# A change to a kernel

A Trainium2 kernel in raw Bass. Each change is traced through the code before it is run; then its result is given, and at the end why.

## The inputs

From the reference program:

~~~python
D_MODEL = 2048
BATCH = 1
SEQ = 512
DEPTH = 1
DEC_BATCH = 1
DEC_SEQ = 32
PAST_LEN = 256
CHUNK = 64
N_META = 16
MIX_WIDTH = D_MODEL
HEAD_DIM = 128
ATTN_WIDTH = MIX_WIDTH // 2
CONV_WIDTH = MIX_WIDTH - ATTN_WIDTH
N_HEADS = ATTN_WIDTH // HEAD_DIM
CONV_GROUP = 128
CONV_K = 3
D_FF = ((8 * D_MODEL // 3 + 255) // 256) * 256
IN_WIDTH = 3 * ATTN_WIDTH + 3 * CONV_WIDTH
SPLITS = [ATTN_WIDTH, 2 * ATTN_WIDTH, 3 * ATTN_WIDTH, 3 * ATTN_WIDTH + CONV_WIDTH, 3 * ATTN_WIDTH + 2 * CONV_WIDTH]
Q_BLOCK = 128
EPS = 1e-6
SB_SCALE = HEAD_DIM ** -0.5
kernel_name = "hymba_stickbreak_shortconv_stream_step"
_drawn_inputs = setup_inputs
def setup_inputs(seed: int = 0) -> dict:
    key = jax.random.key(seed)
    ks = jax.random.split(key, 20)
    f32 = jnp.float32
    def nrm(k, shape, scale):
        return jax.random.normal(k, shape, f32) * scale
    def gain(k, shape):
        return 1.0 + 0.05 * jax.random.normal(k, shape, f32)
    return {
        "x_prompt": nrm(ks[0], (BATCH, SEQ, D_MODEL), 1.0),
        "x_sample": nrm(ks[1], (DEC_BATCH, DEC_SEQ, D_MODEL), 1.0),
        "cache_k": nrm(ks[2], (DEPTH, DEC_BATCH, PAST_LEN, N_HEADS, HEAD_DIM), 1.0),
        "cache_v": nrm(ks[3], (DEPTH, DEC_BATCH, PAST_LEN, N_HEADS, HEAD_DIM), 1.0),
        "state_conv": nrm(ks[4], (DEPTH, DEC_BATCH, CONV_K - 1, CONV_WIDTH), 1.0),
        "meta": nrm(ks[5], (N_META, D_MODEL), 1.0),
        "w_in": nrm(ks[6], (DEPTH, D_MODEL, IN_WIDTH), D_MODEL ** -0.5),
        "w_out": nrm(ks[7], (DEPTH, MIX_WIDTH, D_MODEL), MIX_WIDTH ** -0.5),
        "conv_w": nrm(ks[8], (DEPTH, CONV_K, CONV_WIDTH), CONV_K ** -0.5),
        "g_pre_mix": gain(ks[9], (DEPTH, D_MODEL)),
        "g_post_mix": gain(ks[10], (DEPTH, D_MODEL)),
        "g_attn_out": gain(ks[11], (DEPTH, ATTN_WIDTH)),
        "g_conv_out": gain(ks[12], (DEPTH, CONV_WIDTH)),
        "g_pre_ffn": gain(ks[13], (DEPTH, D_MODEL)),
        "g_post_ffn": gain(ks[14], (DEPTH, D_MODEL)),
        "w_gate": nrm(ks[15], (DEPTH, D_MODEL, D_FF), D_MODEL ** -0.5),
        "w_up": nrm(ks[16], (DEPTH, D_MODEL, D_FF), D_MODEL ** -0.5),
        "w_down": nrm(ks[17], (DEPTH, D_FF, D_MODEL), D_FF ** -0.5),
    }
def setup_inputs(seed=0):
    import zlib
    import numpy as np
    out = dict(_drawn_inputs(seed))
    spreads = {}
    factors = {}
    for name, (base, spread) in spreads.items():
        noise = np.random.default_rng([zlib.crc32(name.encode()), seed]).standard_normal(out[name].shape)
        drawn = base * np.exp(spread * noise) if base else spread * noise
        out[name] = __import__('jax').numpy.asarray(drawn.astype(out[name].dtype))
    for name, factor in factors.items():
        out[name] = (out[name] * factor).astype(out[name].dtype)
    return out
~~~

## The kernel

This version passes the check below. Parts that the changes do not touch are left out, as marked.

~~~python
from contextlib import ExitStack
import concourse.bass as bass
from concourse import mybir
F32 = mybir.dt.float32
F32R = mybir.dt.float32r
ALU = mybir.AluOpType
ACT = mybir.ActivationFunctionType
P = 128
EPS = 1e-6
def build_layer(nc, x_prompt, x_sample, cache_k, cache_v, state_conv, meta, w_in, w_out, conv_w,
                g_pre_mix, g_post_mix, g_attn_out, g_conv_out, g_pre_ffn, g_post_ffn,
                w_gate, w_up, w_down,
                y_prompt, y_sample, new_k_prompt, new_v_prompt, new_conv_prompt,
                new_k_sample, new_v_sample, new_conv_sample, h_scratch):
    D = x_prompt.shape[2]
    SEQ = x_prompt.shape[1]
    NMETA = meta.shape[0]
    TP = NMETA + SEQ
    TS = x_sample.shape[1]
    T = TP + TS
    HALF = T // 2
    LATE = slice(NMETA, T)
    LHALF = (T - NMETA) // 2
    KC = D // P
# ... lines 25 to 31 left out
    SCALE = float(P) ** -0.5
    assert ((T - NMETA) % 4, QB, TAIL, TS, PAST, HEADS, GROUPS) == (0, 4, 16, 32, 2 * P, 8, 8)
    TK = 8
    LEAD = 3
# ... lines 36 to 42 stand in the diff
    KH = KC // 2
    TH = (T - NMETA) // 2
    TL = 2 * TH
    FF = DFF // P
    STEPS = FF
    RING_T = 4
    B11, B21, T2, T3, T1, T4, B22 = range(7)
    A11, A12, S2, S3, S1, A22, S4 = range(7)
    KBS = [4, 4, 4, 4, 3, 3]
    NQ = KC // 4
    DSTEPS = NQ * len(KBS)
    ALL = STEPS + DSTEPS
    XD = 12
    assert 2 * sum(KBS) == FF and KH == 8 and TL == T - NMETA and max(KBS) == 4
# ... lines 57 to 72 left out
    with ExitStack() as ctx:
# ... lines 74 to 77 left out
        def sem(name):
            return ctx.enter_context(nc.semaphore(name))
# ... lines 80 to 88 left out
        w_hi = sb_at("w_hi", 71680, [P, SLOTS, TK * P], F32R)
        w_lo = sb_at("w_lo", 88064, [P, SLOTS, TK * P], F32R)
# ... lines 91 to 96 left out
        neg1_r = sb_at("neg1", 211648, [P, P], F32R)
# ... lines 98 to 124 left out
        XS_AT = {A11: 0, A12: 2, S2: 1, S3: 3, S1: 4, A22: 5, S4: 6}
        xs = [sb_at(f"xs{x}", 17408 * XS_AT[x], [P, 2, KH, TH], F32R) for x in range(7)]
# ... lines 127 to 134 left out
        t_hi = sb_at("t_hi", 137408, [P, RING_T, KH * P], F32R)
# ... lines 136 to 146 left out
        LASTC = KC - 4
        y_sq_last = sb_at("y_sq_last", 93568, [P, 4, TL])
        y_tok = sb_at("y_tok", 0, [P, QB + 1, D])
        rstd_tok = sq_sums[:, 0, :]
        y_sq = [sb_at(f"y_sq{j}", 87040 + j * TL * 4, [P, TL]) for j in range(2)]
# ... lines 152 to 162 left out
        RING = 8
        end = D + RING * T
        h_ring = misc[:, D:end].rearrange("p (s t) -> p s t", s=RING)
# ... lines 166 to 169 left out
        ps = ctx.enter_context(nc.psum_tensor("ps", [P, 8, 512], F32))
# ... lines 171 to 177 left out
        x_loaded = [[sem(f"x_loaded{j}_{h}") for h in range(3)] for j in range(QB + 1)]
# ... lines 179 to 183 left out
        x_turned = sem("x_turned")
        h_left = sem("h_left")
        h_right = sem("h_right")
        x_hi_ready = sem("x_hi_ready")
        x_ready = sem("x_ready")
# ... lines 189 to 191 left out
        h_stored = [sem(f"h_stored{j}") for j in range(RING)]
# ... lines 193 to 195 left out
        ms_log = sem("ms_log")
# ... lines 197 to 264 left out
        product_done = sem("product_done")
# ... lines 266 to 279 left out
        y_added = sem("y_added")
        h2_back_loaded = sem("h2_back_loaded")
        y_squared = sem("y_squared")
        y_sq_added = sem("y_sq_added")
        last_squared = sem("last_squared")
        last_added = sem("last_added")
# ... lines 286 to 295 left out
        def known(x):
            return isinstance(x, int)
# ... lines 298 to 310 left out
        def turned_bank(u, is_y):
            return ps[:, 1 + turn_no(u, is_y) % 7, :]
        block = ctx.enter_context(nc.Block())
        WIDER = 8
        def out_tile(phase, k):
            return 4 * phase[1] + k if phase[0] == 4 else -1
        def raw_slot(phase, k):
            if out_tile(phase, k) >= WIDER and k % 4 >= 2:
                return raw_more[:, (k % 2) * TK * P:(k % 2 + 1) * TK * P]
            return w_raw[:, (k % 2) * TK * P:(k % 2 + 1) * TK * P]
        def raw_loaded(phase, k):
            o = out_tile(phase, k)
            if o >= WIDER:
                in_place = (o - WIDER) // 4 + 1
                if k % 4 >= 2:
                    return out_loaded[k % 2], 16 * in_place
                return w_loaded[k % 2], 16 * (loads_of((4, WIDER // 4, T_OUT), k % 2 - 2) + in_place)
            return w_loaded[k % 2], 16 * loads_of(phase, k)
# ... lines 329 to 335 stand in the diff
            t = tile_no(phase, k)
            engine.wait_ge(hi_ready, t + 1)
            engine.tensor_tensor(w_lo[:, k % SLOTS, :], raw_slot(phase, k),
                                 w_hi[:, k % SLOTS, :].bitcast(F32), ALU.subtract).then_inc(lo_ready, 1)
        def multiply(slot, nk, width, col, x_hi, x_lo, x_at, out, ks, first, last):
            half = out.shape[2]
            token = T - 2 * half
            hi = w_hi[:, slot, :].rearrange("p (k n) -> p k n", k=nk)
            lo = w_lo[:, slot, :].rearrange("p (k n) -> p k n", k=nk)
            for k in ks:
                for w, x, begins, ends in ((hi, x_hi, first and k == 0, False), (hi, x_lo, False, False),
                                           (lo, x_hi, False, last and k == nk - 1)):
# ... lines 348 to 352 left out
        w_in_v = w_in[0].rearrange("(k p) n -> p k n", p=P)
        w_out_v = w_out[0].rearrange("(k p) n -> p k n", p=P)
        gate_up = [w[0].rearrange("(k p) n -> p k n", p=P) for w in (w_gate, w_up)]
# ... lines 356 to 370 stand in the diff
            if step == 0:
                return (panels[0], panel_loaded[0], 16) if half == 0 else (second_panel, second_loaded, 16)
            if step == 1:
                return panels[half], panel_loaded[half], (2 - half) * 16
            load = 2 * step + half
            slot = (load - 2) % 3
            return panels[slot], panel_loaded[slot], 16 * ((load - 2) // 3 + 1 + (slot == 0))
# ... lines 378 to 391 left out
        def raw_tile(i):
            step, q = step_of(i)
            if q == T2:
                return t2_of(step)
            half, n = {B11: (0, 0), T1: (0, 0), T3: (0, 1), B21: (1, 0), T4: (1, 0), B22: (1, 1)}[q]
            return block_of_weights(step, half, n)
# ... lines 398 to 403 stand in the diff
        def down_banks(d, q):
            pair = {"a": 3 * (d % 2), "c": 1, "b": 2}["acababa"[q]]
            return ps[:, 2 * pair:2 * pair + 2, 0:TH]
# ... lines 407 to 409 left out
        def _(sp):
# ... lines 411 to 420 left out
            def load(phase, k, src):
                t = tile_no(phase, k)
                o = out_tile(phase, k)
                if o >= WIDER + 4:
                    sp.wait_ge(lo_ready, t - 3)
                elif o >= WIDER + 2:
                    sp.wait_ge(n1_ready, HEADS + GROUPS)
                elif not known(t) or t >= 2:
                    sp.wait_ge(lo_ready, t - 1)
                dst = raw_slot(phase, k).rearrange("p (k n) -> p k n", k=src.shape[-2])
                sp.dma_start(dst, src).then_inc(raw_loaded(phase, k)[0], 16)
            def load_pair(p, bases):
                phase = (PAIR_T, p, 0)
# ... lines 434 to 453 left out
            for c in range(KC):
# ... lines 455 to 457 left out
                sp.wait_ge(h_right, c + 1)
                sp.dma_start(h_scr[:, c, :], h_ring[:, c % RING, :]).then_inc(h_stored[c % RING], 16)
# ... lines 460 to 465 left out
            def load_out(q):
                at_col = q % (KC // 2) * 2 * P
                for k in range(4):
                    load((4, q, T_OUT), k, w_out_v[:, TK * (k % 2):TK * (k % 2 + 1),
                                                   at_col + k // 2 * P:at_col + (k // 2 + 1) * P])
# ... lines 471 to 477 left out
            for j in range(RING):
                sp.wait_ge(h_stored[j], 16 * (KC // RING))
            for q in range(2, KC):
                load_out(q)
                if q < 6:
# ... lines 483 to 489 stand in the diff
                    src = gate_up[step % 2][:, KH * half:KH * (half + 1), step // 2 * 2 * P:(step // 2 + 1) * 2 * P]
                else:
                    b, m = (step - STEPS) // NQ, (step - STEPS) % NQ
# ... lines 493 to 501 left out
            for step in range(1, ALL):
                if step == 1:
                    sp.wait_ge(tile_lo, ring(0, T1) + 1)
                elif step > 2:
# ... lines 506 to 510 left out
                else:
                    sp.wait_ge(tile_lo, ring(step - 1, T1) + 1)
# ... lines 513 to 517 left out
                if step == ALL - NQ + 1:
                    sp.wait_ge(product_done, 7 * (ALL - NQ))
# ... lines 520 to 528 left out
        def _(pe):
            acts = (act_hi, act_lo)
            halves_of_tile = (list(range(TK // 2)), list(range(TK // 2, TK)))
            def chunk(phase, k, no, points, late=False):
# ... lines 533 to 535 left out
                for half in range(2):
                    pe.wait_ge(lo_ready, tile_no(phase, k + half) + 1)
# ... lines 538 to 547 left out
            for c in range(KC + 3):
                if c < KC:
                    if c >= 3:
                        pe.wait_ge(h_left, c - 2)
                        pe.wait_ge(h_right, c - 2)
# ... lines 553 to 559 left out
                    mm.then_inc(x_turned, 1)
# ... lines 561 to 563 left out
                if c >= 3:
                    k = c - 3
                    if k % TK == 0:
                        pe.wait_ge(lo_ready, k // TK + 1)
                    pe.wait_ge(x_ready, k + 1)
                    mm = multiply(k // TK, TK, P, 0, act_hi, act_lo, k // TK * TK, acc[0], [k % TK],
                                  k < TK, k >= TK)
                    if k % TK == TK - 1:
                        mm.then_inc((first_used, chunk_done)[k // TK], 1)
            pe.wait_ge(h_left, KC)
            pe.wait_ge(h_right, KC)
            def input_sums():
                pe.wait_ge(diag_ready, 1)
                for j in range(QB + 1):
                    n = P if j < QB else TAIL + TS
                    mm = nc.tensor.matmul((bank_a, bank_b)[j // 4][:, j % 4 * P:j % 4 * P + n], neg1[0:n, :],
                                          buf_e[0:n, j * P:j * P + n], start=j % 4 == 0, stop=True,
                                          skip_group_check=True)
# ... lines 582 to 593 left out
            def scores(a):
# ... lines 595 to 608 left out
                into(bank_b[0:TS, BNN - B1:BTT - B1], kT[:, TP:T], qT[:, TP:T]).then_inc(z_ready, 1)
# ... lines 610 to 649 left out
            def norm_main(n, *bank_free):
# ... lines 651 to 653 left out
                into(bank_d, neg1_r[:, :], sq_lo).then_inc(n1_ready, 1)
            def norm_ends(n, bank=None):
                if bank is None:
                    pe.wait_ge(n1_log, n + 1)
                    bank = bank_d
# ... lines 659 to 744 left out
            def out_part(e, half, ks):
                t, n = e // KC, e % KC
                slot = (2 * e + half) % SLOTS
                hi, lo = (w[:, slot, :].rearrange("p (k n) -> p k n", k=TK) for w in (w_hi, w_lo))
# ... lines 749 to 766 left out
            for c in range(KC + lag):
                for e, k in ((0, c), (1, c - lag)):
                    if not 0 <= k < KC:
                        continue
                    if k % TK == 0:
                        pe.wait_ge(lo_ready, T_OUT + 2 * e + k // TK + 1)
                    if e == 0:
                        pe.wait_ge(*mix_chunk(c))
                    out_part(e, k // TK, [k % TK])
                if c == 6:
                    last_norm_and_rows()
            for e in range(2, 2 * KC):
# ... lines 779 to 782 left out
                for half in range(2):
                    pe.wait_ge(lo_ready, T_OUT + 2 * e + half + 1)
                    out_part(e, half, list(range(TK)))
                if e == KC:
                    out_sums(0)
                if e == KC + 9:
                    pe.wait_ge(h2_summed, 4)
                    nc.tensor.matmul(ps[:, 5, 0:TH], neg1[:, :], h2_sq[0][:, 0, :], start=True, stop=True)\
                        .then_inc(ms_ready, 1)
            out_sums(1)
            def pre_product(k):
                step, q = k // 2, k % 2
# ... lines 795 to 801 stand in the diff
                                              start=c == 0 and w is hi and part == 0, stop=c == KH - 1 and w is lo,
                                              skip_group_check=True)
                mm.then_inc(product_done, 1)
            def h2_sums(g):
                pe.wait_ge(h2_squared, 4 + g + 1)
                for c in range(4 * g, 4 * g + 4):
# ... lines 808 to 816 stand in the diff
                pre_product(k)
            for g in range(2):
                h2_sums(g)
# ... lines 820 to 831 stand in the diff
                    for w, part in ((hi, 0), (hi, 1), (lo, 0)):
                        mm = nc.tensor.matmul(out, w[:, k, :], xs[x][:, part, k, :],
                                              start=begins and k == 0 and w is hi and part == 0,
                                              stop=k == KH - 1 and w is lo, skip_group_check=True)
                mm.then_inc(product_done, 1)
            xs_needed = {A11: 1, A12: 3, S2: 5, S3: 6, S1: 7, A22: 4, S4: 8}
# ... lines 838 to 844 stand in the diff
                    if step == 0:
                        pe.wait_ge(xs_lo, xs_needed[q])
                    if q == B11 and step >= 2:
                        pe.wait_ge(*((silu_made, 4 * j), (c12_up, j))[step % 2])
                    if q == B21 and step >= 2:
# ... lines 850 to 854 left out
                    if q == T1:
# ... lines 856 to 860 left out
                    product(step_bank(step, "acababa"[q]), i, q, q in (B11, B21, T3), True)
            for d in range(DSTEPS):
                b, m = d // NQ, d % NQ
                for q in range(7):
# ... lines 865 to 881 left out
                    if in_y > 0:
                        pe.wait_ge(y_added, in_y)
                    hi, lo = tile_of(t_hi, i), tile_of(t_lo, i)
# ... lines 885 to 891 left out
                    mm.then_inc(product_done, 1)
            def token_sums(x, begins=False, ends=False):
                for j in range(QB + 1):
                    n = rows_of(j)
                    mm = nc.tensor.matmul(ps[0:n, 0, j:j + 1], x[:, j * P:j * P + n], neg1[:, 0:1],
                                          start=begins and j == 0, stop=ends, skip_group_check=True)
                return mm
# ... lines 899 to 914 left out
            pe.wait_ge(y_added, 7 * (DSTEPS - 1) + 2)
            for u in range(3):
                turn_unit(u, 0)
# ... lines 918 to 928 stand in the diff
                if u + 3 < UNITS:
                    turn_unit(u + 3, 0)
        @block.scalar
        def _(act):
            A = nc.scalar.activation
# ... lines 934 to 949 left out
            def make_rstd(r):
                act.wait_ge(ms_ready, r + 1)
                if r:
                    out = rstd[:, tokens_of((r - 1) // 2)]
                    A(out, ps[:, 3 + r, 0:TH], ACT.Ln, scale=-1.0 / D, bias=eps[:, 0:1]).then_inc(ms_log, 1)
                else:
                    out = rstd[:, 0:T]
                    A(out[:, 0:MAIN], bank_a[:, 0:MAIN], ACT.Ln, scale=-1.0 / D, bias=eps[:, 0:1])
                    A(out[:, MAIN:T], bank_b[:, 0:T - MAIN], ACT.Ln, scale=-1.0 / D, bias=eps[:, 0:1])\
                        .then_inc(ms_log, 1)
                act.wait_ge(ms_log, r + 1)
                A(out, out, ACT.Exp, scale=-0.5).then_inc(rstd_ready, 1)
# ... lines 962 to 967 left out
            def norm_finish(n, bank=bank_d):
# ... lines 969 to 972 left out
                A(buf_e[:, LATE], buf_e[:, LATE], ACT.Exp, scale=-0.5).then_inc(norm_ready, 1)
# ... lines 974 to 981 left out
            def soft_finish(a):
                act.wait_ge(abs_ready, a + 1)
                A(soft, soft, ACT.Exp, scale=-1.0).then_inc(exp_ready, 1)
                act.wait_ge(exp_ready, a + 1)
                A(soft, soft, ACT.Ln, bias=1.0).then_inc(log_ready, 1)
            def softplus_high(a):
                act.wait_ge(sp_ready, a + 1)
                A(sp_hi, relu, ACT.Copy).then_inc(sp_hi_ready, 1)
# ... lines 990 to 994 left out
            def square_mix(src, n, ready):
# ... lines 996 to 998 left out
                A(buf_e[:, LATE], src[:, LATE], ACT.Square).then_inc(sq_ready, 1)
                act.wait_ge(sq_ready, n + 1)
                A(sq_hi, buf_e[:, NMETA:TP], ACT.Copy).then_inc(sq_hi_ready, 1)
            def square_row(src, out, made, added_up, c):
                if not known(c) or c > 1:
# ... lines 1004 to 1006 left out
                A(out, src, ACT.Square).then_inc(made, 1)
            for at_col, rows in ((C_STATE, state_conv[0, 0]), (C_CONVW, conv_w[0]),
# ... lines 1009 to 1012 left out
                act.dma_start(col_rows[at_col:at_col + rows.shape[0], :], rows).then_inc(cols_loaded, 16)
            def square_x(h, j):
# ... lines 1015 to 1019 left out
                    act.wait_ge(x_squared, k - 1)
                A(squares_out[0:n, k % 2, :],
                  x_tok[j][0:n, h * D // 2:(h + 1) * D // 2], ACT.Square,
# ... lines 1023 to 1041 stand in the diff
                act.wait_ge(h_right, c + 1)
                A(act_hi[:, c, :], h_ring[:, s, :], ACT.Copy, scale=cols[:, C_PREMIX + c:C_PREMIX + c + 1])\
                    .then_inc(x_hi_ready, 1)
                if c % 2:
                    square_x(c // 2 // (QB + 1), c // 2 % (QB + 1))
                if c in (6, 12):
                    round_weights((PAIR_T, 0, 0), c // 6)
            for j in range(KC // 2 - QB - 1, QB + 1):
                square_x(1, j)
            def head(p, u, i, has_attention, has_norm):
                a, n = i - 1, i - 2
                for s in range(6):
# ... lines 1054 to 1057 left out
                    round_weights((PAIR_T, p, 0), 6 * u + s + LEAD)
                    if s == 0:
                        if has_attention:
                            act.wait_ge(kc_turned, i)
                        else:
                            act.wait_ge(x_squared, 2 * (QB + 1))
                            for j in range(RING):
                                act.wait_ge(h_stored[j], 16 * (KC // RING))
# ... lines 1066 to 1155 left out
            def x_high(x, src, *ready, k=0, n=KH):
                act.wait_ge(*ready)
                nc.scalar.copy(xs[x][:, 0, k:k + n, :], src).then_inc(xs_hi, 1)
            def square_stream(t, g):
                act.wait_ge(h2_made, 4 * t + g + 1)
                h = x_block(4 * g, 4, t)
                A(h2_sq[t][:, 4 * g:4 * g + 4, :], h, ACT.Square).then_inc(h2_squared, 1)
                act.dma_start(h_scr[:, 4 * g:4 * g + 4, tokens_of(t)], h).then_inc(h2_stored, 16)
            act.wait_ge(mixed, end)
            for e in range(2 * KC):
# ... lines 1166 to 1168 left out
                for half in range(2):
                    ahead = 2 * e + half + LEAD
                    if 2 * e + half >= 2 and e < 2 * KC - 1:
                        round_weights((4, ahead // 4, T_OUT), ahead % 4)
# ... lines 1173 to 1177 left out
                A(squares[n % 2][:, t * TH:(t + 1) * TH], ps[:, n % 4, 0:TH], ACT.Square).then_inc(sq_made, 1)
# ... lines 1179 to 1185 left out
                if e == KC + 11:
                    x_high(A11, x_block(0, KH // 2, 0), x_normed, 2, n=KH // 2)
                if e == KC + 12:
# ... lines 1189 to 1200 stand in the diff
                    act.wait_ge(t_made, 4 * step + {T1: 1, T2: 2, T3: 3, T4: 4}[q])
# ... lines 1202 to 1207 stand in the diff
                tile_high(ring(0, q))
            make_rstd(4)
            act.wait_ge(product_done, PRE)
            x_high(A22, x_block(KH, KH, 1), x_normed, 8)
            x_high(S2, s2_raw[:, :, :], s_made, 2)
            def silu(block, ready):
                act.wait_ge(*ready)
                A(block, block, ACT.Silu).then_inc(silu_made, 1)
            def finish_gate(step, j):
                silu(quarter(gate, 1, 0), (c21_made, step + 1))
                act.wait_ge(product_done, products_by(step, B22))
                A(quarter(gate, 0, 1), step_bank(step, "a"), ACT.Silu).then_inc(silu_made, 1)
            def copy_out(out, step, q, letter, made):
                act.wait_ge(product_done, products_by(step, q))
# ... lines 1222 to 1226 left out
                A(out[step % 2][:, :], step_bank(step, letter), ACT.Copy).then_inc(made, 1)
# ... lines 1228 to 1239 left out
            def load_hidden_after(step, q):
# ... lines 1241 to 1245 left out
                for i in first:
                    act.wait_ge(product_done, 7 * LAST + i // 2 + 1)
                    load_hidden(i)
                d = step - STEPS
                if d >= 0 and d % NQ == NQ - 1 and 0 <= q < 7:
                    i = d // NQ * 7 + q + XD
                    if i < 7 * len(KBS):
                        act.wait_ge(product_done, 7 * step + q + 1)
                        load_hidden(i)
            for step in range(STEPS):
# ... lines 1256 to 1263 left out
                if step:
                    tile_high(ring(step, T1))
# ... lines 1266 to 1274 left out
                load_hidden_after(step, 2)
                if step == 0:
                    act.wait_ge(tile_lo, ring(0, B22) + 1)
# ... lines 1278 to 1287 stand in the diff
                    silu(quarter(gate, 1, 1), (c22_made, step + 1))
                tile_high(ring(step + 1, T2))
            def scale_chunk(c):
                A(y_of(c), y_of(c), ACT.Copy, scale=cols[:, C_POSTFFN + c:C_POSTFFN + c + 1]).then_inc(y_scaled, 1)
            def square_chunks(d, n):
                for c in (4 * (d % NQ) + 2 * n, 4 * (d % NQ) + 2 * n + 1):
                    act.wait_ge(y_added, 7 * d + 6 + n)
                    square_row(y_of(c), y_sq[c % 2][:, :], y_squared, y_sq_added, c)
                    act.wait_ge(y_squared, c + 1)
                    scale_chunk(c)
            for d in range(DSTEPS):
# ... lines 1299 to 1312 left out
            act.wait_ge(y_added, 7 * DSTEPS - 2)
            A(y_sq_last[:, 2:4, tokens[1]], last[:, 2:4, tokens[1]], ACT.Square).then_inc(last_squared, 1)
            for c in (LASTC, LASTC + 1):
                act.wait_ge(y_added, 7 * DSTEPS - 1)
                square_row(y_of(c), y_sq[c % 2][:, :], y_squared, y_sq_added, c)
                act.wait_ge(y_squared, c + 1)
                scale_chunk(c)
            act.wait_ge(y_added, 7 * DSTEPS)
            A(y_sq_last[:, 2:4, tokens[0]], last[:, 2:4, tokens[0]], ACT.Square).then_inc(last_squared, 1)
# ... lines 1322 to 1324 left out
            def copy_h(u):
# ... lines 1326 to 1328 left out
                A(y_tok[0:n, j, 4 * P * g:4 * P * (g + 1)], turned_bank(u, 0)[0:n, :], ACT.Copy).then_inc(h_copied, 1)
            copy_h(0)
            act.wait_ge(ms_ready, 6)
            A(rstd_tok, ps[:, 0, 0:QB + 1], ACT.Ln, scale=-1.0 / D, bias=eps[:, 0:1]).then_inc(ms_log, 1)
            act.wait_ge(ms_log, 6)
            A(rstd_tok, rstd_tok, ACT.Exp, scale=-0.5).then_inc(rstd_ready, 1)
# ... lines 1335 to 1337 left out
        def _(dve):
# ... lines 1339 to 1367 left out
            def softplus(a):
                dve.wait_ge(log_ready, a + 1)
                V.tensor_tensor(relu, relu, soft, ALU.add).then_inc(sp_made, 1)
# ... lines 1371 to 1373 left out
            def outputs(a):
                dve.wait_ge(o_ready, a + 1)
                V.tensor_copy(buf_g[:, NMETA:TP], bank_d)
                V.tensor_copy(buf_g[:, TP:T], bank_c[:, 0:TS]).then_inc(o_copied, 1)
# ... lines 1378 to 1393 left out
            def conv_input(no, par, g):
# ... lines 1395 to 1399 left out
                V.tensor_tensor(uext[:, 4 + TP:4 + T], acc[par][:, 1, TP - HALF:HALF], kT[:, TP:T],
# ... lines 1401 to 1405 left out
                V.tensor_copy(ulast[:, 2:4, bass.ds(g, 1)], uext[:, 2 + T:4 + T].unsqueeze(2))\
# ... lines 1407 to 1409 left out
            def copy_left(c):
                dve.wait_ge(x_turned, c + 1)
                if c >= RING:
# ... lines 1413 to 1418 stand in the diff
            rest_of_weights((PAIR_T, 0, 0), 0)
            dve.wait_ge(cols_ready, 1)
            for c in range(KC):
                s = c % RING
# ... lines 1423 to 1425 left out
                V.scalar_tensor_tensor(out=act_lo[:, c, :], in0=h_ring[:, s, :], scalar=column(C_PREMIX + c),
                                       in1=act_hi[:, c, :].bitcast(F32), op0=ALU.mult,
                                       op1=ALU.subtract).then_inc(x_ready, 1)
            dve.wait_ge(lo_ready, LEAD)
            for j in range(RING):
                dve.wait_ge(h_stored[j], 16 * (KC // RING))
            def diagonals():
                dve.wait_ge(x_squared, 2 * (QB + 1))
                V.tensor_tensor(sq_sums[:, 0, :], sq_sums[:, 0, :], sq_sums[:, 1, :], ALU.add)\
# ... lines 1435 to 1484 left out
            def group(p, u, i, first_pair=False):
                last, g, no = HEADS - 1, i - HEADS, 3 * i
                begins = first_pair and u == 0
                for s in range(6):
# ... lines 1489 to 1507 left out
                    if s == 3:
                        copy_chunk(no + 1, (3 * u + 1) % 2, kT)
                        dve.wait_ge(chunk_copied, no + 2)
                        V.tensor_tensor(kT[:, 0:T], kT[:, 0:T], rstd[:, :], ALU.mult).then_inc(c_scaled, 1)
# ... lines 1512 to 1560 left out
            def add_mix(t, g):
# ... lines 1562 to 1564 left out
                V.tensor_tensor(h, h, wide_c[:, 4 * g:4 * g + 4, tokens_of(t)], ALU.add).then_inc(h2_made, 1)
            def fold_squares(level):
# ... lines 1567 to 1569 left out
                V.tensor_tensor(x[:, 0:n, :], x[:, 0:n, :], x[:, n:2 * n, :], ALU.add).then_inc(h2_summed, 1)
# ... lines 1571 to 1582 left out
            for e in range(2 * KC):
                t, n = e // KC, e % KC
                for half in range(2):
                    ahead = 2 * e + half + LEAD
# ... lines 1587 to 1611 left out
                    normalize(0, 12, 4)
                if e == KC + 12:
                    x_rest(A11, 1, x_block(0, 0, 0, KH // 2), n=KH // 2)
                if e == KC + 13:
# ... lines 1616 to 1622 stand in the diff
                V.tensor_tensor(tile_of(t_lo, i), raw_tile(i), tile_of(t_hi, i).bitcast(F32), ALU.subtract)\
                    .then_inc(tile_lo, 1)
            def combine(step, q):
# ... lines 1626 to 1632 stand in the diff
                    dve.wait_ge(t_made, 4 * step + 1)
                if q == T4:
                    dve.wait_ge(t_made, 4 * step + 2)
                out, x, y = {T1: (b11, b12, b11), T2: (t2, b22, b11), T3: (b12, b22, b12), T4: (b21, b21, t2)}[q]
                V.tensor_tensor(out, x, y, ALU.subtract).then_inc(t_made, 1)
            a11, a21 = (x_block(0, t) for t in range(2))
            a12, a22 = (x_block(KH, t) for t in range(2))
            for g in range(-1, 4):
                if g + 1 < 4:
# ... lines 1642 to 1647 stand in the diff
            combine(0, T4)
            for q in (T2, T3, T1):
                tile_rest(ring(0, q))
# ... lines 1651 to 1655 left out
            V.tensor_tensor(s1_raw[:, :, :], a21, a22, ALU.add).then_inc(s_made, 1)
            dve.wait_ge(product_done, PRE)
# ... lines 1658 to 1665 left out
            def c11(step):
                dve.wait_ge(product_done, products_by(step, B21))
# ... lines 1668 to 1672 left out
            def c22(step):
                dve.wait_ge(product_done, products_by(step, T1))
# ... lines 1675 to 1677 left out
            def c21(step):
                dve.wait_ge(product_done, products_by(step, T4))
# ... lines 1680 to 1682 left out
            def times_gate(step):
                dve.wait_ge(product_done, products_by(step, B22))
# ... lines 1685 to 1699 left out
            def hidden_sums(j):
                dve.wait_ge(hid_made, j + 1)
                V.tensor_tensor(s1, d21, d22, ALU.add).then_inc(hid_summed, 1)
# ... lines 1703 to 1712 left out
            for step in range(STEPS):
# ... lines 1714 to 1723 left out
                if step:
                    tile_rest(ring(step, T1))
# ... lines 1726 to 1735 left out
                    hidden_rest(step // 2 - 1)
                tile_rest(ring(step, B22))
                if step == 0:
# ... lines 1739 to 1750 stand in the diff
                tile_rest(ring(step + 1, T2))
            def take_down(d, q):
                t, n, before = {B11: (0, 0, None), B21: (0, 0, B11), T2: (1, 0, None), T3: (1, 1, None),
                                T1: (1, 1, T3), T4: (1, 0, T2), B22: (0, 1, None)}[q]
                c = 4 * (d % NQ) + 2 * n
                y = y_parts[c // KH][:, c % KH:c % KH + 2, t * TH:(t + 1) * TH]
                dve.wait_ge(product_done, 7 * (STEPS + d) + q + 1)
                if d == KH // 4 and q == B11:
                    dve.wait_ge(hid_stored, 32 * (FF // 2))
                if before is not None:
                    dve.wait_ge(y_added, 7 * d + before + 1)
                elif d >= NQ:
                    dve.wait_ge(y_added, 7 * (d - NQ) + 7)
                if before is None and d < NQ:
                    V.tensor_copy(y, down_banks(d, q)).then_inc(y_added, 1)
                else:
                    V.tensor_tensor(y, down_banks(d, q), y, ALU.add).then_inc(y_added, 1)
            for d in range(DSTEPS):
# ... lines 1769 to 1772 left out
                if d == DSTEPS - 1:
                    dve.wait_ge(y_added, 7 * d)
                    V.memset(ps[:, 0, 0:QB + 1], 0.0).then_inc(sums_clear, 1)
# ... lines 1776 to 1793 left out
                if more:
                    tile_rest(ring(step + 1, B11))
                    combine(step + 1, T1)
                take_down(d, T1)
                if more:
                    combine(step + 1, T2)
                    tile_rest(ring(step + 1, B21))
                take_down(d, T4)
                if more:
# ... lines 1803 to 1810 stand in the diff
                n, f = rows_of(j), slice(4 * P * g, 4 * P * (g + 1))
                dve.wait_ge(h_copied, u + 1)
                dve.wait_ge(y_turned, u + 1)
                V.scalar_tensor_tensor(out=y_tok[0:n, j, f], in0=turned_bank(u, 1)[0:n, :], scalar=rstd_tok[0:n, j:j + 1],
                                       in1=y_tok[0:n, j, f], op0=ALU.mult, op1=ALU.add).then_inc(y_made, 1)
        def add_square(pool, total, square, made, added_up, c):
# ... lines 1817 to 1819 left out
            else:
                pool.wait_ge(added_up, c)
                ins = nc.gpsimd.tensor_tensor(total, total, square, ALU.add)
            ins.then_inc(added_up, 1)
        @block.gpsimd
        def _(pool):
# ... lines 1826 to 1868 left out
def kernel(**inputs):
# ... lines 1870 to 1877 left out
    _, seq, d = inputs["x_prompt"].shape
    _, ts, _ = inputs["x_sample"].shape
    tp = inputs["meta"].shape[0] + seq
    depth, _, _, heads, hd = inputs["cache_k"].shape
# ... lines 1882 to 1890 left out
~~~

## The check

Each version is built for the chip and then run in the instruction-level simulator with its race detector on. The run must end, and the outputs must be finite and agree with the reference within bounds. A version can fail by a data race, a semaphore race, a deadlock, NaN or inf, wrong values, a read of memory that it has not written, or a refusal by the build. The simulator fills memory that was never written with NaN and refuses most reads of bytes that still belong to an earlier tile.

## Change 1, to the kernel above

~~~diff
--- before.py
+++ after.py
@@ -36,7 +36,7 @@
     SLOTS = 4
     PAIR_T = 12
     IN_T = PAIR_T * (HEADS + GROUPS) // 2
-    OUT_T = 4 * KC + 4
+    OUT_T = 4 * KC + 6
     CH_OUT = IN_T // 2
     T_OUT = IN_T
     T_FF = IN_T + OUT_T
@@ -329,7 +329,9 @@
         def round_weights(phase, k):
             t = tile_no(phase, k)
             nc.scalar.wait_ge(*raw_loaded(phase, k))
-            if not known(t) or t >= SLOTS:
+            if out_tile(phase, k) >= 4 * KC + SLOTS:
+                nc.scalar.wait_ge(product_done, k - SLOTS + 1)
+            elif not known(t) or t >= SLOTS:
                 nc.scalar.wait_ge(*tile_used(phase, k - SLOTS))
             nc.scalar.copy(w_hi[:, k % SLOTS, :], raw_slot(phase, k)).then_inc(hi_ready, 1)
         def rest_of_weights(phase, k, engine=nc.vector):
@@ -356,15 +358,16 @@
         w_down_v = w_down[0].rearrange("(j h p) n -> p h j n", h=2, p=P)
         LAST = STEPS - 1
         first_pair = [sum(KBS[:b]) for b in range(len(KBS) + 1)]
-        PRE = 4
+        EARLY = 3
+        PRE = 2 * EARLY
         def products_by(step, q):
-            if step == 1 and q <= B21:
-                return q + 3
-            return 7 * step + q + (3 if step == 0 and q > B21 else 1)
+            if step < EARLY:
+                return 2 * step + q + 1 if q <= B21 else PRE + 5 * step + q - 1
+            return 7 * step + q + 1
         def ring(step, q):
-            return 7 * step + q - (2 if step == 0 else PRE)
+            return 5 * step + q - 2 if step < EARLY else 7 * step + q - PRE
         def step_of(i):
-            return (0, i + 2) if i < 5 else divmod(i + PRE, 7)
+            return (i // 5, i % 5 + 2) if i < 5 * EARLY else divmod(i + PRE, 7)
         def tokens_of(t):
             return slice(NMETA + t * TH, NMETA + (t + 1) * TH)
         def panel_of(step, half):
@@ -398,6 +401,8 @@
         def tile_of(tiles, i):
             return in_tile(tiles[:, i % RING_T, :], step_of(i)[0])
         def step_bank(step, letter):
+            if step == EARLY - 1 and letter != "b":
+                return ps[:, 3 if letter == "a" else 7, 0:TH]
             return ps[:, 4 * (step % 2) + "acb".index(letter), 0:TH]
         def quarter(buf, t, n):
             return buf[:, ((1, 2), (0, 3))[t][n], :]
@@ -483,7 +488,8 @@
                     c0 = 4 * (q - 2)
                     sp.dma_start(resid[:, c0:c0 + 4, :], h_scr[:, c0:c0 + 4, :]).then_inc(h_loaded, 16)
             for k in range(PRE):
-                load((4, KC, T_OUT), k, gate_up[k // 2][:, TK * (k % 2):TK * (k % 2 + 1), 0:P])
+                at_col = k // 4 * 2 * P
+                load((4, KC, T_OUT), k, gate_up[k // 2 % 2][:, TK * (k % 2):TK * (k % 2 + 1), at_col:at_col + P])
             def load_panel(step, half):
                 _, loaded, _ = panel_of(step, half)
                 if step < STEPS:
@@ -795,7 +801,7 @@
                 pe.wait_ge(lo_ready, T_OUT + 4 * KC + k + 1)
                 pe.wait_ge(xs_lo, 3 if q else 2)
                 pe.wait_ge(out_copied, 2 * KC)
-                hi, lo = (w[:, k, :].rearrange("p (k n) -> p k n", k=TK) for w in (w_hi, w_lo))
+                hi, lo = (w[:, k % SLOTS, :].rearrange("p (k n) -> p k n", k=TK) for w in (w_hi, w_lo))
                 for c in range(KH):
                     for w, part in ((hi, 0), (hi, 1), (lo, 0)):
                         mm = nc.tensor.matmul(step_bank(step, "ac"[q]), w[:, c, :], xs[q][:, part, c, :],
@@ -808,9 +814,13 @@
                     mm = nc.tensor.matmul(ps[:, 7, 0:TH], neg1[:, :], h2_sq[1][:, c, :], start=c == 0, stop=c == KC - 1)
                 if g == 3:
                     mm.then_inc(ms_ready, 1)
-            def keep_busy(n):
+            def keep_busy(n, bank):
                 for _ in range(n):
-                    nc.tensor.matmul(ps[:, 3, 0:TH], neg1_r[:, :], xs[A11][:, 0, 0, :], start=True, stop=True,
+                    nc.tensor.matmul(ps[:, bank, 0:TH], neg1_r[:, :], xs[A11][:, 0, 0, :], start=True, stop=True,
+                                     skip_group_check=True)
+            def keep_busy_last(n):
+                for _ in range(n):
+                    nc.tensor.matmul(ps[:, 5, 0:2 * P], neg1_r[:, :], t_hi[:, 0, 0:2 * P], start=True, stop=True,
                                      skip_group_check=True)
             pe.wait_ge(ms_log, 3)
             for k in range(3):
@@ -820,12 +830,14 @@
             pre_product(3)
             for g in range(2, 4):
                 h2_sums(g)
-            keep_busy(36)
+            pre_product(4)
+            pe.wait_ge(ms_log, 5)
+            pre_product(5)
             pe.wait_ge(rstd_ready, 5)
-            keep_busy(68)
+            keep_busy(48, 2)
             for ready, n in (((s_made, 1), 18), ((s_made, 2), 16), ((xs_lo, 4), 16), ((s_made, 3), 15)):
                 pe.wait_ge(*ready)
-                keep_busy(n)
+                keep_busy(n, 2)
             def product(out, i, x, begins, ends):
                 hi, lo = tile_of(t_hi, i), tile_of(t_lo, i)
                 for k in range(KH):
@@ -838,7 +850,7 @@
             for step in range(STEPS):
                 j = step // 2
                 for q in range(7):
-                    if step < 2 and q <= B21:
+                    if step < EARLY and q <= B21:
                         continue
                     i = ring(step, q)
                     pe.wait_ge(tile_lo, i + 1)
@@ -918,11 +930,11 @@
             pe.wait_ge(sums_clear, 1)
             pe.wait_ge(y_sq_added, LASTC)
             token_sums(y_sq_sum, begins=True)
-            for c in (LASTC, LASTC + 1):
-                pe.wait_ge(y_squared, c + 1)
-                token_sums(y_sq[c % 2])
-            pe.wait_ge(last_added, 1)
+            pe.wait_ge(y_added, 7 * DSTEPS - 1)
+            keep_busy_last(8)
+            pe.wait_ge(last_added, 3)
             token_sums(y_sq_last[:, 3, :], ends=True).then_inc(ms_ready, 1)
+            keep_busy_last(6)
             pe.wait_ge(y_added, 7 * DSTEPS)
             for u in range(UNITS):
                 turn_unit(u, 1)
@@ -1023,19 +1035,9 @@
                   accum_out=sq_sums[0:n, h, j:j + 1]).then_inc(x_squared, 1)
             act.wait_ge(const_ready, 4)
             A(rstd[:, 0:1], eps[:, 0:1], ACT.Copy)
-            def copy_right(c):
-                act.wait_ge(x_turned, c + 1)
-                if c >= RING:
-                    act.wait_ge(h_stored[c % RING], 16 * (c // RING))
-                    act.wait_ge(x_ready, c - RING + 1)
-                A(h_ring[:, c % RING, 3 * P:T], ps[:, 3 + 2 * (c % 3), 0:T - 3 * P], ACT.Copy)\
-                    .then_inc(h_right, 1)
-            copy_right(0)
             round_weights((PAIR_T, 0, 0), 0)
             for c in range(KC):
                 s = c % RING
-                if c + 1 < KC:
-                    copy_right(c + 1)
                 if c == 0:
                     act.wait_ge(cols_ready, 1)
                 act.wait_ge(h_left, c + 1)
@@ -1189,12 +1191,12 @@
                     x_high(A11, x_block(KH // 2, KH // 2, 0), x_normed, 2, k=KH // 2, n=KH // 2)
                 if e == KC + 13:
                     x_high(A12, x_block(KH, KH, 0), x_normed, 4)
-            for ahead in range(4 * KC + LEAD - 2, OUT_T):
+            for ahead in range(4 * KC + LEAD - 2, 4 * KC + SLOTS):
                 round_weights((4, ahead // 4, T_OUT), ahead % 4)
             def tile_high(i):
                 step, q = step_of(i)
                 if i >= RING_T:
-                    act.wait_ge(product_done, i + 1)
+                    act.wait_ge(product_done, i - RING_T + PRE + 1)
                 if q in (B11, B21):
                     act.wait_ge(*panel_of(step, q)[1:])
                 elif q != B22:
@@ -1202,6 +1204,8 @@
                 nc.scalar.copy(tile_of(t_hi, i), raw_tile(i)).then_inc(tile_hi, 1)
             make_rstd(3)
             for g in range(4):
+                if g < PRE - SLOTS:
+                    round_weights((4, KC, T_OUT), SLOTS + g)
                 square_stream(1, g)
             load_log_table(2)
             for q in (T2, T3, T1):
@@ -1278,10 +1282,10 @@
                     act.wait_ge(xs_lo, 7)
                     x_high(S4, x_block(KH, KH, 0), s_made, 4)
                 copy_out(m7, step, T3, "b", m7_copied)
-                if step:
+                if step + 1 >= EARLY:
                     tile_high(ring(step + 1, B11))
                 load_hidden_after(step, 3)
-                if step:
+                if step + 1 >= EARLY:
                     tile_high(ring(step + 1, B21))
                 if is_gate:
                     silu(quarter(gate, 0, 0), (c11_made, step + 1))
@@ -1413,6 +1417,8 @@
                     dve.wait_ge(h_stored[c % RING], 16 * (c // RING))
                 V.tensor_copy(h_ring[:, c % RING, 0:3 * P], ps[:, 2 + 2 * (c % 3), 0:3 * P])\
                     .then_inc(h_left, 1)
+                V.tensor_copy(h_ring[:, c % RING, 3 * P:T], ps[:, 3 + 2 * (c % 3), 0:T - 3 * P])\
+                    .then_inc(h_right, 1)
             copy_left(0)
             dve.wait_ge(cols_turned, 1)
             V.tensor_copy(cols[:, :], bank_d[:, 0:NCOL]).then_inc(cols_ready, 1)
@@ -1616,7 +1622,7 @@
                     x_rest(A11, 2, x_block(0, 0, KH // 2, KH // 2), k=KH // 2, n=KH // 2)
                 if e == KC + 14:
                     x_rest(A12, 3, x_block(KH, 0))
-            for ahead in range(4 * KC + LEAD - 2, OUT_T):
+            for ahead in range(4 * KC + LEAD - 2, 4 * KC + SLOTS):
                 rest_of_weights((4, ahead // 4, T_OUT), ahead % 4)
             def tile_rest(i):
                 dve.wait_ge(tile_hi, i + 1)
@@ -1626,7 +1632,7 @@
                 b11, b12 = (block_of_weights(step, 0, n) for n in range(2))
                 b21, b22 = (block_of_weights(step, 1, n) for n in range(2))
                 t2 = t2_of(step)
-                if q == T1 and step < 2:
+                if q == T1 and step < EARLY:
                     dve.wait_ge(*panel_of(step, 0)[1:])
                 if q == T2:
                     dve.wait_ge(*panel_of(step, 1)[1:])
@@ -1642,6 +1648,8 @@
                     scale_mix(1, g + 1)
                 if g >= 0:
                     add_mix(1, g)
+                    if g < PRE - SLOTS:
+                        rest_of_weights((4, KC, T_OUT), SLOTS + g)
             combine(0, T1)
             combine(0, T2)
             combine(0, T3)
@@ -1739,12 +1747,12 @@
                     x_rest(S4, 8, a12)
                     dve.wait_ge(xs_lo, 8)
                     c11(step)
-                if step:
+                if step + 1 >= EARLY:
                     tile_rest(ring(step + 1, B11))
                 combine(step + 1, T1)
                 c22(step)
                 combine(step + 1, T2)
-                if step:
+                if step + 1 >= EARLY:
                     tile_rest(ring(step + 1, B21))
                 c21(step)
                 combine(step + 1, T3)
@@ -1803,8 +1811,12 @@
                     combine(step + 1, T3)
                     tile_rest(ring(step + 1, T2))
             take_down(DSTEPS - 1, B22)
+            dve.wait_ge(y_squared, LASTC + 2)
+            V.tensor_tensor(y_sq[0][:, :], y_sq[0][:, :], y_sq[1][:, :], ALU.add).then_inc(last_added, 1)
             dve.wait_ge(last_squared, 2)
             V.tensor_tensor(y_sq_last[:, 3, :], y_sq_last[:, 2, :], y_sq_last[:, 3, :], ALU.add).then_inc(last_added, 1)
+            dve.wait_ge(last_added, 2)
+            V.tensor_tensor(y_sq_last[:, 3, :], y_sq[0][:, :], y_sq_last[:, 3, :], ALU.add).then_inc(last_added, 1)
             dve.wait_ge(rstd_ready, 6)
             for u in range(UNITS):
                 g, j = u // (QB + 1), u % (QB + 1)
~~~

### Trace

1. Hunks in order.
 - `OUT_T` goes from 68 to 70, so `T_FF` = 166.
 - `round_weights` gets a `product_done` wait for out tiles from 68 on.
 - `EARLY = 3`, `PRE = 6`; new `products_by`, `ring`, `step_of`.
 - `step_bank` puts step 2's a and c in banks 3 and 7.
 - SP loads six early tiles.
 - `pre_product` uses `k % SLOTS`; `keep_busy` moves to bank 2; `keep_busy_last` writes bank 5.
 - Products 4 and 5 are added; PE skips B11/B21 for steps 0 to 2.
 - The tail sum becomes DVE adds counted by `last_added`.
 - `copy_right` leaves ACT; DVE does both copies and increments `h_right`.
 - ACT and DVE loops stop at `4*KC+SLOTS`; tiles 4 and 5 are handled in the g loops.
 - `tile_high` wait, `step + 1 >= EARLY` guards, and combine's `step < EARLY` follow.

2. Index maps. For step 0, q=2..6 `ring` gives 0..4; step 1 gives 5..9; step 2 gives 10..14; step 3, q=0 gives 21-6 = 15. `step_of(14)` = (2,6), `step_of(15)` = divmod(21,7) = (3,0). `products_by(0,T2)` = 6+0+2-1 = 7, `(2,B22)` = 6+10+6-1 = 21, `(3,B11)` = 22. Early ones give 1..6, in the order of `pre_product`. The maps agree.

3. Ring reuse. Tile i is product i+PRE+1. Slot i%4 was last read by tile i-4, product i-4+7 = i+3. The wait is `i - RING_T + PRE + 1` = i+3. For i=4 it is 7, product (0,T2), which needs tile 0 only. Neither too early nor circular.

4. Early weights. k=4: `out_tile` 68, `raw_slot` w_raw half 0, `in_place` = 60//4+1 = 16, one load after k=0's 15. SP waits `lo_ready, t - 3`, which is tile 64 fully split. Source columns 256:384 of `gate_up[0]`: step 2 is gate, column `step // 2 * 2 * P` = 256, and k=4,5 are row halves 0 and 1. Right data.
 `w_hi` slot 0 is rewritten after `product_done` 1 and slot 1 after 2; DVE's `w_lo` write follows `hi_ready`. PE's last read of each slot is therefore closed.

5. Can this loop close on itself? ACT at g=0 waits for product 0, which needs `xs_lo` 2, `ms_log` 3, and lo tile 64: all earlier than `make_rstd(3)` on ACT and DVE. At g=0 DVE issues `add_mix(1,0)` and then the rest of tile 68, while ACT rounds 68 and then squares. ACT g=1 needs product 1. Product 3 needs only tile 67. Product 5 waits `ms_log` 5, from `make_rstd(4)`, after tile_high 0..2, which need `combine(0,T1)`, `combine(0,T2)`, `combine(0,T3)` and step 0 panels. Those panels' SP waits are left out; nothing printed makes them wait for product 5. No cycle in the printed lines.

6. Overlays. `w_hi` spans 71680..88064 and `w_lo` 88064..104448. xs is 17408 bytes each: S1 lies at 69632, A22 at 87040. ACT's `x_high(A22...)` follows `act.wait_ge(product_done, PRE)` = 6, and DVE has the same wait. Thus xs cannot overwrite weights of products 4 or 5. The addresses of `w_raw`, panels and `h2_sq` are left out, so their overlap with the longer-lived `w_raw` cannot be decided.

7. PSUM before step 0. Bank 3 for product 4: out tiles' banks `n % 4` were freed by `out_copied` 2*KC, and ACT's squares precede the `h2_squared` waits PE passed. Bank 7 for product 5: `h2_sums` wrote it and `make_rstd(4)` reads it through `ps[:, 3 + r]`; its Ln increments `ms_log` to 5, which PE awaits. `keep_busy` now writes bank 2, so it cannot clear bank 3's `has_written` bits. Step 0's T3 begins bank 2 anew.

8. Do banks 3 and 7 survive until step 2? Steps 0 and 1 use 0,1,2 and 4,5,6. Then T2 of step 2 accumulates onto bank 3, where product 4's start set the bits. Skipping B11 at step 2 also skips the wait `silu_made, 4`. Does T3 of step 2 then overwrite bank 2 while step 0 reads it? PE needs `tile_lo` 12. DVE makes that after `c21(0)` in its queue, and ACT's tile_high for it comes after step 0's `copy_out` of bank b and its `silu` waits on `c21_made`. Both readers stay ahead. Step 2's early product count likewise frees `copy_out` sooner, yet ACT has already passed step 0's `c22_made` silu.

9. Panels. With B11's tile gone at step 2, `combine(2,T1)` must see the panel itself: `q == T1 and step < EARLY` waits it. T2 waits half 1 always. ACT's B22 tile has no panel wait but follows T4's `t_made`, which follows that. SP's step 2 wait is tile_lo `ring(1,T1)+1` = 8, reachable. The waits for step > 2 are partly left out.

10. Front copies. The ACT waits removed are `x_turned`, `h_stored` and `x_ready`. DVE's `copy_left` has the first two before both copies. The `x_ready` reader of `h_ring` is DVE itself, as for the left columns, and the `x_turned` that `copy_left` awaits comes after PE's waits on `x_ready` for the older chunks. ACT's own read is covered if DVE awaits `x_hi_ready` before `act_lo`, a left-out line, but that op reads `act_hi` and so needs it. ACT waits `h_left` and `h_right`, both DVE's now; PE waits both before reusing the banks. One incrementer each, no cycle.

11. Tail adds. `y_squared` LASTC+2 = 14 means chunks 12 and 13 are squared into `y_sq[0]`, `y_sq[1]`. The pool's older reads were finished by `y_sq_added` 12, as ACT's reuse needs. DVE add one gives `last_added` 1; add two, after `last_squared` 2, gives 2; add three waits 2, so both RAWs have semaphores, the condition the Trainium skill's Vector page sets. PE waits 3. The sum holds chunks 12..15, plus `y_sq_sum`: complete, none double.

12. Bank 5 in `keep_busy_last`. d=23: b is pair 2, banks 4 and 5, last read by T4, q=5, count 7*23+6 = 167 = `7 * DSTEPS - 1`, exactly the wait. The first three turned units must sit in banks 1..3, since only those are free at `7*(DSTEPS-1)+2`. The sums are in bank 0, so the start in bank 5 leaves them alone. The second batch precedes y turns on PE's own queue. `t_hi[:, 0, 0:2P]` was written by ring tiles PE has awaited, F32R on both operands, 256 columns: legal.

13. Weighing. No printed line yields a fault. The riskiest new access is product 5 into bank 7, closed by `pe.wait_ge(ms_log, 5)`; next is w_hi reuse, closed by `product_done, k - SLOTS + 1`. Remaining doubt is the unseen placement of `w_raw` and SP's unseen waits. The forecast is a pass.

Verdict before the run: it passes the check (chance of passing: 77 in 100).

### Result

The version passed the check. It also gave the right result on a Trainium2 chip.

## Why change 1 passed

A near version failed with a data race:

~~~text
PsumBankConflict: PSUM bank conflict (core 0): PE WRITE(ps) and the earlier DVE READ(ps) both use PSUM bank 7, partitions 0-31, and nothing orders them: the earlier instruction is DVE instruction #1847 and engine PE is only synchronized with DVE instructions through #1845.
Prior Instruction I-27861 : DVE TensorTensor wait:S[y_added]>=140 out=[dt.float32@y_right_101_set+3264:[[4352, 128], [544, 2], [1, 272]]] in=[dt.float32@ps_set+3072:[[4096, 128], [512, 2], [1, 272]], dt.float32@y_right_101_set+3264:[[4352, 128], [544, 2], [1, 272]]] op=AluOpType.add  update:S[y_added]++1
[cut]
~~~

From that version to this one:

~~~diff
--- before.py
+++ after.py
@@ -821,5 +821,5 @@
             def keep_busy_last(n):
                 for _ in range(n):
-                    nc.tensor.matmul(ps[:, 7, 0:2 * P], neg1_r[:, :], t_hi[:, 0, 0:2 * P], start=True, stop=True,
+                    nc.tensor.matmul(ps[:, 5, 0:2 * P], neg1_r[:, :], t_hi[:, 0, 0:2 * P], start=True, stop=True,
                                      skip_group_check=True)
             pe.wait_ge(ms_log, 3)
@@ -931,4 +931,5 @@
             pe.wait_ge(y_sq_added, LASTC)
             token_sums(y_sq_sum, begins=True)
+            pe.wait_ge(y_added, 7 * DSTEPS - 1)
             keep_busy_last(8)
             pe.wait_ge(last_added, 3)
~~~

The likeliest break was the filler `keep_busy_last(8)` in the tail. It starts on PE while DVE may still be draining the last down products. The near version wrote bank 7 with no wait on those reads.

Its message names a DVE TensorTensor with `S[y_added]>=140`, reading `ps` from 3072, which is banks 6 and 7, and writing `y_right` at +3264. That is `take_down(23, B22)`: letter "a" with d odd gives pair 3, 7*(23-4)+7 = 140, and c = 14 gives 6*544 = 3264. This take-down raises `y_added` to 168, and nothing had made PE wait for it.

The passing version writes bank 5, in pair 2. That pair's last reader is T4 of d=23, whose increment makes 7*23+6 = 167. `pe.wait_ge(y_added, 7 * DSTEPS - 1)` is exactly 167, so the filler may run beside the B22 read of banks 6 and 7 but not beside T4's read of bank 5. Both edits matter: the wait at 167 alone would not cover bank 7, and bank 5 without it would lack that order.

The rule, that two engines may not touch one bank and quadrant unordered, stands in the message and in the Trainium skill's PSUM page. The other tail risk, the chained adds, is ordered by `last_added` 2 and then 3.

The trace in hindsight. The forecast was right. Step 12 decided it: bank 5, T4 as last reader, count 167, all confirmed on recount, and it is the spot where the near version failed.

Step 5 has one false phrase: "Product 3 needs only tile 67". It also waits `xs_lo` 3 and `out_copied`, and stands behind `h2_sums(0)` and `h2_sums(1)`, so `h2_squared` 6. No cycle follows, since ACT's added waits ask for `product_done` 1 and 2. Step 3 slips in the same way with "needs tile 0 only": tile 0 is the only ring tile that product (0,T2) needs, but PE also waits `xs_needed[q]`, which is `xs_lo` 5, and reaches that product only after product 5 and the `keep_busy` waits.

Steps 5, 6, 9 and 10 rested partly on left-out lines, and step 12 inferred the turned banks without the body of `turn_no`. The simulator pass settles the `w_raw` overlap and SP-wait doubts for the checker; the chip run showed a right result.

To carry over. When filler matmuls are added on PE near a kernel's tail, find the last reader of the PSUM bank they write and check that PE's wait covers that reader, counting both banks of a two-bank read.
